# A change to a kernel

A Trainium2 kernel in Tile for eight cores. Each change is traced through the code before it is run; then its result is given, and at the end why.

## The inputs

From the reference program:

~~~python
D_MODEL = 1024
BATCH = 1
SEQ = 2048
DEPTH = 2
GRID_W = 64
CTX_LEN = 256
BRANCH_W = D_MODEL // 4
D_MIX = 4 * BRANCH_W
MLA_V_DIM = 64
MLA_HEADS = BRANCH_W // MLA_V_DIM
MLA_NOPE_DIM = 64
MLA_ROPE_DIM = 32
MLA_QK_DIM = MLA_NOPE_DIM + MLA_ROPE_DIM
MLA_Q_RANK = 192
MLA_KV_RANK = 128
GQA_HEAD_DIM = 64
GQA_HEADS = BRANCH_W // GQA_HEAD_DIM
GQA_KV_HEADS = GQA_HEADS // 2
CHUNK = 128
CM_GROUPS = 4
CM_GDIM = BRANCH_W // CM_GROUPS
FNET_GROUPS = 4
Q_BLOCK = 128
ROPE_THETA = 10000.0
EPS = 1e-6
IN_SPLITS = (
    MLA_Q_RANK, MLA_KV_RANK, MLA_ROPE_DIM, BRANCH_W,
    GQA_HEADS * GQA_HEAD_DIM, GQA_KV_HEADS * GQA_HEAD_DIM, GQA_KV_HEADS * GQA_HEAD_DIM, BRANCH_W,
    BRANCH_W, BRANCH_W, BRANCH_W,
    BRANCH_W, BRANCH_W,
)
IN_WIDTH = sum(IN_SPLITS)
SPLIT_IDX = tuple(sum(IN_SPLITS[: i + 1]) for i in range(len(IN_SPLITS) - 1))
kernel_name = "hybrid_parallel_groups_mla_gqa_gmlp_fnet_dit"
_drawn_inputs = setup_float32
def setup_float32(seed: int = 0) -> dict:
    key = jax.random.key(0)
    ks = jax.random.split(key, 24)
    f32 = jnp.float32
    def nrm(k, shape, scale):
        return jax.random.normal(k, shape, f32) * scale
    def gain(k, shape):
        return 1.0 + 0.02 * jax.random.normal(k, shape, f32)
    L, D = DEPTH, D_MODEL
    return {
        "x": nrm(ks[0], (BATCH, SEQ, D), 1.0),
        "c": nrm(ks[1], (BATCH, D), 1.0),
        "ctx": nrm(ks[2], (BATCH, CTX_LEN, D), 1.0),
        "c_ctx": nrm(ks[3], (D,), 1.0),
        "norm_g": gain(ks[4], (L, D)),
        "w_mod": nrm(ks[5], (L, D, 3 * D), 0.5 * D ** -0.5),
        "b_mod": nrm(ks[6], (L, 3 * D), 0.02),
        "w_in": nrm(ks[7], (L, D, IN_WIDTH), D ** -0.5),
        "mla_q_norm": gain(ks[8], (L, MLA_Q_RANK)),
        "mla_w_uq": nrm(ks[9], (L, MLA_Q_RANK, MLA_HEADS * MLA_QK_DIM), MLA_Q_RANK ** -0.5),
        "mla_kv_norm": gain(ks[10], (L, MLA_KV_RANK)),
        "mla_w_ukv": nrm(ks[11], (L, MLA_KV_RANK, MLA_HEADS * (MLA_NOPE_DIM + MLA_V_DIM)), MLA_KV_RANK ** -0.5),
        "mla_qn": gain(ks[12], (L, MLA_QK_DIM)),
        "mla_kn": gain(ks[13], (L, MLA_QK_DIM)),
        "gqa_qn": gain(ks[14], (L, GQA_HEAD_DIM)),
        "gqa_kn": gain(ks[15], (L, GQA_HEAD_DIM)),
        "cm_ln_g": gain(ks[16], (L, BRANCH_W)),
        "cm_ln_b": nrm(ks[17], (L, BRANCH_W), 0.02),
        "cm_w_s": nrm(ks[18], (L, CM_GROUPS, CHUNK, CHUNK), CHUNK ** -0.5),
        "cm_b_s": gain(ks[19], (L, CM_GROUPS, CHUNK)),
        "fnet_w": nrm(ks[20], (L, BRANCH_W, BRANCH_W), BRANCH_W ** -0.5),
        "w_out": nrm(ks[21], (L, D_MIX, D), D_MIX ** -0.5),
    }
def setup_float32(seed=0):
    import zlib
    import numpy as np
    out = dict(_drawn_inputs(seed))
    spreads = {}
    factors = {'ctx': 8.0,
     'c_ctx': 8.0,
     'norm_g': 7.781,
     'b_mod': 2.866,
     'mla_q_norm': 21.376,
     'mla_w_uq': 5.269,
     'mla_kv_norm': 24.051,
     'mla_qn': 8.0,
     'mla_kn': 8.0,
     'gqa_qn': 8.0,
     'gqa_kn': 8.0,
     'cm_ln_g': 8.0,
     'cm_ln_b': 8.0,
     'cm_b_s': 8.0}
    for name, (base, spread) in spreads.items():
        noise = np.random.default_rng([zlib.crc32(name.encode()), seed]).standard_normal(out[name].shape)
        drawn = base * np.exp(spread * noise) if base else spread * noise
        out[name] = __import__('jax').numpy.asarray(drawn.astype(out[name].dtype))
    for name, factor in factors.items():
        out[name] = (out[name] * factor).astype(out[name].dtype)
    return out
def setup_inputs():
    return {k: jnp.asarray(v).astype(jnp.bfloat16) for k, v in setup_float32(0).items()}
~~~

## The kernel

This version passes the check below. Parts that the changes do not touch are left out, as marked.

~~~python
import contextlib
import numpy as np
import ml_dtypes
import concourse.bass as bass
from concourse import mybir
BF = mybir.dt.bfloat16
F32 = mybir.dt.float32
HF = mybir.dt.float16
ALU = mybir.AluOpType
ACTF = mybir.ActivationFunctionType
AX = mybir.AxisListType
EPS = 1e-6
AXES = ("core_a", "core_b", "hbm")
GRP = [list(range(8))]
NT = 288
VW = 646
def input_shard_spec():
    return {
        "x": (None, AXES, None),
        "ctx": (None, AXES, None),
        "w_mod": (None, None, AXES),
        "b_mod": (None, AXES),
    }
def _bf(a):
    return np.ascontiguousarray(a).astype(ml_dtypes.bfloat16)
def _rot(d):
    r = np.zeros((d, d))
    h = d // 2
    for i in range(h):
        r[i, i + h] = -1.0
        r[i + h, i] = 1.0
    return r
def _consts():
    off, parts = {}, []
    pos = 0
    def add(name, a):
        nonlocal pos
        b = np.zeros((128, a.shape[1]))
        b[: a.shape[0]] = a
        off[name] = pos
        pos += a.shape[1]
        parts.append(b)
    add("ident", np.eye(128))
    rm = np.zeros((96, 96))
    rm[64:80, 64:80] = _rot(16)
    rm[80:96, 80:96] = _rot(16)
    add("rtm", rm.T)
    rg = np.zeros((128, 128))
    for i in range(4):
        rg[32 * i : 32 * i + 32, 32 * i : 32 * i + 32] = _rot(32)
    add("rtg", rg.T)
    ob = np.zeros((128, 128))
    ob[:64, :64] = 1
    ob[64:, 64:] = 1
    add("oblk", ob)
    add("ones", np.ones((128, 128)))
    i64 = np.arange(64)
    ang = 2 * np.pi * np.outer(i64, i64) / 64
    cc = np.kron(np.eye(2), np.cos(ang)) * (0.5 / 8)
    sc = np.kron(np.eye(2), -np.sin(ang)) * (0.5 / 8)
    add("cc", cc)
    add("sc", sc)
    return _bf(np.concatenate(parts, 1)), off, pos
def _rope_tabs():
    def tab(d, pos):
        inv = 10000.0 ** (-np.arange(0, d, 2) / d)
        a = pos[None, :] * inv[:, None]
        a = np.concatenate([a, a], 0)
        return np.cos(a), np.sin(a)
    tm = np.zeros((8, 96, 2, NT), np.float32)
    tg = np.zeros((8, 128, 2, NT), np.float32)
    tm[:, :, 0] = 1
    tg[:, :, 0] = 1
    for r in range(8):
        p = np.arange(256 * r, 256 * r + 256)
        row, col = p // 64, p % 64
        c1, s1 = tab(16, row)
        c2, s2 = tab(16, col)
        tm[r, 64:80, 0, :256], tm[r, 64:80, 1, :256] = c1, s1
        tm[r, 80:96, 0, :256], tm[r, 80:96, 1, :256] = c2, s2
        c1, s1 = tab(32, row)
        c2, s2 = tab(32, col)
        for o in (0, 64):
            tg[r, o : o + 32, 0, :256], tg[r, o : o + 32, 1, :256] = c1, s1
            tg[r, o + 32 : o + 64, 0, :256], tg[r, o + 32 : o + 64, 1, :256] = c2, s2
    return tm.reshape(8, 96, 2 * NT), tg.reshape(8, 128, 2 * NT)
def _dft_tabs():
    t = np.arange(2048).reshape(16, 128)
    out = np.zeros((8, 128, 8, 2, 2, 128), np.float32)
    outc = np.zeros((8, 128, 2, 2, 32), np.float32)
    tc_ = np.arange(256).reshape(2, 128)
    n = 1 / np.sqrt(2048.0)
    for r in range(8):
        for par in range(2):
            s = np.arange(256 * r + par, 256 * r + 256, 2)
            a = 2 * np.pi * ((t[:8, :, None] * s[None, None, :]) % 2048) / 2048
            out[r, :, :, par, 0] = np.cos(a).transpose(1, 0, 2) * n
            out[r, :, :, par, 1] = np.sin(a).transpose(1, 0, 2) * n
        s = np.arange(32 * r, 32 * r + 32)
        a = 2 * np.pi * ((tc_[:, :, None] * s[None, None, :]) % 256) / 256
        outc[r, :, :, 0] = np.cos(a).transpose(1, 0, 2) / 16
        outc[r, :, :, 1] = np.sin(a).transpose(1, 0, 2) / 16
    return _bf(out.reshape(8, 128, 4096)), _bf(outc.reshape(8, 128, 128))
def kernel(tc, ins, outs):
    nc = tc.nc
    ins = {k: v[tuple(slice(None) for _ in v.shape)] for k, v in ins.items()}
    cb_np, off, ncb = _consts()
    tm_np, tg_np = _rope_tabs()
    df_np, dfc_np = _dft_tabs()
    cb_d = nc.inline_tensor(cb_np, name="cb")
    tm_d = nc.inline_tensor(tm_np, name="tabm")
    tg_d = nc.inline_tensor(tg_np, name="tabg")
    df_d = nc.inline_tensor(df_np, name="dftx")
    dfc_d = nc.inline_tensor(dfc_np, name="dftc")
    idf_d = nc.inline_tensor(np.eye(48, dtype=np.float32), name="idf")
    ki_np = np.zeros((32, 8, 6, NT), np.float16)
    ki_np[0, :, 0:4] = 1
    ki_d = nc.inline_tensor(ki_np.reshape(32, 8 * 6 * NT), name="kinit")
    def D(t):
        return t[:] if not isinstance(t, bass.AP) else t
    with (
        tc.sbuf_pool(name="cst", bufs=1) as cst,
        tc.psum_pool(name="ps", bufs=1) as ps,
        contextlib.ExitStack() as es,
    ):
        st_es = contextlib.ExitStack()
        st = st_es.enter_context(tc.sbuf_pool(name="st", bufs=1))
        pid = nc.sync.partition_id()
        dma = nc.sync.dma_start
        def A(name="a"):
            return ps.tile([128, 512], F32, name="psa", tag="a", bufs=3)
        def MM():
            return ps.tile([128, 1024], F32, name="psm", tag="mm", bufs=2)
        def after(ins_, prev, sync=True):
            cl = mybir.DependencyClass.Sync if sync else mybir.DependencyClass.NoSync
            tc.add_manual_dep(ins_.ins, prev.ins.name, mybir.DependencyInfo(cl, mybir.DependencyReason.DATA), reason="order")
        vc0 = st.tile([16, 128], BF, name="vc0")
        dma(out=vc0[0:8, :], in_=ins["c"].rearrange("o (k p) -> (o k) p", p=128))
        dma(out=vc0[8:16, :], in_=ins["c_ctx"].rearrange("(k p) -> k p", p=128))
        cb = cst.tile([128, ncb], BF, name="cbs")
        dma(out=cb[:], in_=cb_d[:])
        wm = cst.tile([128, 2, 8, 384], BF, name="wm", tag="Vall")
        dma(out=wm[:, 0], in_=ins["w_mod"][0].rearrange("(k p) c -> p k c", p=128))
        bm = st.tile([2, 2, 384], BF, name="bm")
        dma(out=bm[:], in_=ins["b_mod"].partition_broadcast(2))
        xin = st.tile([128, 2, 1024], BF, name="xin")
        dma(out=xin[:], in_=ins["x"][0].rearrange("(h p) d -> p h d", p=128))
        cin = st.tile([32, 1024], BF, name="cin")
        dma(out=cin[:], in_=ins["ctx"][0])
        vr = st.tile([64, 128], BF, name="vr")
        nc.vector.memset(vr[:], 0.0)
        dma(out=vr[16:32, :], in_=ins["norm_g"].rearrange("l (k p) -> (l k) p", p=128))
        idf = cst.tile([48, 48], F32, name="idfs")
        dma(out=idf[:], in_=idf_d[:])
        dma(out=vr[32:34, :], in_=ins["mla_kv_norm"][:, :])
        dma(out=vr[34:36, :], in_=ins["mla_q_norm"][:, 0:128])
        dma(out=vr[36:38, 0:64], in_=ins["mla_q_norm"][:, 128:192])
        dma(out=vr[38:40, 0:96], in_=ins["mla_qn"][:, :])
        dma(out=vr[40:42, 0:96], in_=ins["mla_kn"][:, :])
# ... lines 160 to 162 left out
        WG = {"w0": (0, 352), "w1": (608, 512), "w2": (2144, 256), "w3": (352, 256), "w4": (1120, 1024), "w5": (2400, 256)}
        def load_w(l, names, W):
            for nm in names:
                c0, n = WG[nm]
                w = cst.tile([128, 8, n], BF, name=f"{nm}_{l}", tag=nm)
                if nm == "w0":
                    for d0, s0, n0 in ((224, 192, 128), (0, 0, 192), (192, 320, 32)):
                        dma(out=w[:, :, d0 : d0 + n0], in_=ins["w_in"][l, :, s0 : s0 + n0].rearrange("(k p) c -> p k c", p=128))
                else:
                    dma(out=w[:], in_=ins["w_in"][l, :, c0 : c0 + n].rearrange("(k p) c -> p k c", p=128))
                W[nm] = w
                if nm == "w0":
                    u = cst.tile([128, 2, 384], BF, name=f"wuq_{l}", tag="wuq")
                    dma(out=u[:, 0, :], in_=ins["mla_w_uq"][l, 0:128, :])
                    dma(out=u[0:64, 1, :], in_=ins["mla_w_uq"][l, 128:192, :])
                    W["uq"] = u
                    u = cst.tile([128, 512], BF, name=f"wukv_{l}", tag="wukv")
                    dma(out=u[:], in_=ins["mla_w_ukv"][l])
                    W["ukv"] = u
        def load_fw(l, W):
            fw = cst.tile([128, 2, 256], BF, name=f"fw_{l}", tag="fw")
            dma(out=fw[:], in_=ins["fnet_w"][l].rearrange("(k p) c -> p k c", p=128))
            W["fw"] = fw
        def load_wo(l):
            wo = cst.tile([128, 8, 1024], BF, name=f"wo_{l}", tag="w4")
            dma(out=wo[:], in_=ins["w_out"][l].rearrange("(k p) c -> p k c", p=128))
            return wo
        def C(nm, n, p=128, p_lo=0):
            return cb[p_lo:p, off[nm] : off[nm] + n]
        ident = C("ident", 128)
        ones = C("ones", 128)
        nc.scalar.preload_act_table_set("natural_log_exp_and_others")
        Kall = cst.tile([128, 8, 6, NT], HF, name="Kall", tag="Kall")
        Call = nc.dram_tensor("Call", [32, 8, VW + 256], BF, kind="Internal")
        Modd = [nc.dram_tensor(f"Modd{l}", [2, 8, 384], F32, kind="Internal") for l in range(2)]
        xk = cst.tile([96, 6, NT], HF, name="xk")
        xv = cst.tile([128, 2, VW], BF, name="xv")
        xc = cst.tile([32, VW + 256], BF, name="xc")
        qm = cst.tile([128, 4, NT], HF, name="qm")
        qg = cst.tile([128, 4, NT], HF, name="qg")
        nmz = cst.tile([128, 4, 2, 128], HF, name="nmz")
# ... lines 204 to 210 left out
        cps = ps.tile([128, 1024], BF, name="psb", tag="a", bufs=3)
        nc.tensor.transpose(out=cps[:, 0:16], in_=vc0[:, :], identity=C("ident", 16, 16))
        vcc = st.tile([128, 16], F32, name="vcc")
        nc.vector.tensor_copy(vcc[:], cps[:, 0:16])
        ce = st.tile([128, 16], F32, name="ce")
# ... lines 216 to 218 left out
        cs = st.tile([128, 2, 8], HF, name="cs")
        nc.vector.tensor_mul(cs[:].rearrange("p a k -> p (a k)"), ce[:], vcc[:])
        mods = cst.tile([2, 2, 384], F32, name="mods")
        modc = cst.tile([128, 2, 24, 2], F32, name="modc")
        Amod = cst.tile([128, 2, 2, 8], F32, name="Amod")
        vc_ = cst.tile([128, 64], F32, name="vcols")
        def mod_vec(l):
            mp = A()
            for k in range(8):
                nc.tensor.matmul(mp[0:2, 0:384], lhsT=cs[:, :, k], rhs=wm[:, l, k, :], start=k == 0, stop=k == 7)
            return nc.vector.tensor_add(mods[:, l, :], mp[0:2, 0:384], bm[:, l, :])
        def mod_send(l):
            with tc.collective(replica_groups=GRP, shared_outs=[Modd[l][:]], sems=1) as cc:
                (recv,) = cc.sems
                inc = cc.remote_dma_broadcast_einops(Modd[l][:], mods[:, l, :], remote_sem=recv, repeat="R p f -> S p R f")
                cc.wait_inc(recv, inc, acquire=[Modd[l][:]])
        def mod_cols(l, pool):
            mrow = pool.tile([48, 128], F32, name=f"mrow{l}", tag="mrow")
            nc.scalar.dma_start(out=mrow[:], in_=Modd[l][:].rearrange("c r (j p) -> (c r j) p", p=128))
            tp = A()
            nc.tensor.transpose(out=tp[:, 0:48], in_=mrow[:], identity=idf[:])
            nc.vector.tensor_copy(modc[:, l].rearrange("p j c -> p c j"), tp[:, 0:48].rearrange("p (c j) -> p c j", c=2))
            for cnd in range(2):
                nc.vector.scalar_tensor_tensor(
                    out=Amod[:, l, cnd, :], in0=modc[:, l, 8:16, cnd], scalar=1.0, in1=vc_[:, 16 + 8 * l : 24 + 8 * l], op0=ALU.add, op1=ALU.mult
                )
# ... lines 245 to 251 left out
        tabg = cst.tile([128, 2, NT], F32, name="tabgs")
        dma(out=tabg[:], in_=tg_d[bass.ds(pid, 1), :, :].rearrange("o p (a t) -> (o p) a t", a=2))
        tabm = cst.tile([96, 2, NT], F32, name="tabms")
        dma(out=tabm[:], in_=tm_d[bass.ds(pid, 1), :, :].rearrange("o p (a t) -> (o p) a t", a=2))
        load_w(0, ["w2", "w4"], W0)
        lng = cst.tile([128, 2, 256], BF, name="lng")
        dma(out=lng[:], in_=ins["cm_ln_g"].partition_broadcast(128))
        lnb = cst.tile([128, 2, 256], BF, name="lnb")
        dma(out=lnb[:], in_=ins["cm_ln_b"].partition_broadcast(128))
        dma(out=Kall[96:128].rearrange("p r h t -> p (r h t)"), in_=ki_d[:])
        p0 = (pid % 4) * 32
        cbs = cst.tile([1, 8, 128], BF, name="cbsr")
        dma(out=cbs[:], in_=ins["cm_b_s"].rearrange("l g p -> (l g p)").unsqueeze(0).rearrange("o (a p) -> o a p", p=128))
        cbc = cst.tile([1, 4, 32], BF, name="cbcr")
        dma(out=cbc[:], in_=ins["cm_b_s"][0:1, :, bass.ds(p0, 32)])
        load_w(0, ["w3", "w5"], W0)
        load_fw(0, W0)
        dfx = cst.tile([128, 8, 2, 256], BF, name="dfxs")
        dma(out=dfx[:], in_=df_d[bass.ds(pid, 1), :, :].rearrange("o p (a b t) -> (o p) a b t", a=8, b=2))
        dfc = cst.tile([128, 2, 64], BF, name="dfcs")
        dma(out=dfc[:], in_=dfc_d[bass.ds(pid, 1), :, :].rearrange("o p (a t) -> (o p) a t", a=2))
        xT = cst.tile([128, 8, NT], F32, name="xT")
        for k2 in range(4):
            tpx = ps.tile([128, 2, 512], BF, name="psb2", tag="a", bufs=3)
            for kk in range(2):
                k = 2 * k2 + kk
                for h in range(2):
                    nc.tensor.transpose(out=tpx[:, kk, h * 128 : h * 128 + 128], in_=xin[:, h, k * 128 : k * 128 + 128], identity=ident)
                nc.tensor.transpose(out=tpx[:, kk, 256:288], in_=cin[:, k * 128 : k * 128 + 128], identity=C("ident", 32, 32))
            if k2 % 2:
                nc.scalar.copy(xT[:, 2 * k2 : 2 * k2 + 2, :], tpx[:, :, 0:NT])
            else:
                nc.vector.tensor_copy(xT[:, 2 * k2 : 2 * k2 + 2, :], tpx[:, :, 0:NT])
        cps = ps.tile([128, 1024], BF, name="psb", tag="a", bufs=3)
        nc.tensor.transpose(out=cps[:, 0:64], in_=vr[:, :], identity=C("ident", 64, 64))
        nc.vector.tensor_copy(vc_[:], cps[:, 0:64])
        mod_cols(0, st)
        mod_vec(1)
        Vall = cst.tile([128, 8, 2 * VW], BF, name="Vall", tag="Vall")
        st_es.close()
        wk = es.enter_context(tc.sbuf_pool(name="wk", bufs=2, reuse_waits="tile"))
        cws = wk.tile([128, 8, 128], BF, name="cws", tag="t10", bufs=1)
        dma(out=cws[:], in_=ins["cm_w_s"].rearrange("l g p q -> p (l g) q"))
        cwc = wk.tile([32, 4, 128], BF, name="cwc", tag="att", bufs=1)
        dma(out=cwc[:], in_=ins["cm_w_s"][0, :, bass.ds(p0, 32), :].rearrange("g p q -> p g q"))
        def token_mix():
            wsT = cst.tile([128, 8, 128], BF, name="wsT")
            for g2 in range(2):
                tpw = ps.tile([128, 4, 128], BF, name="psb3", tag="a", bufs=3)
                for g in range(4):
                    nc.tensor.transpose(out=tpw[:, g, :], in_=cws[:, g2 * 4 + g, :], identity=ident)
                nc.vector.tensor_copy(wsT[:, g2 * 4 : g2 * 4 + 4, :], tpw[:])
            wsTc = wk.tile([128, 4, 32], BF, name="wsTc", bufs=1)
            tpw = ps.tile([128, 4, 32], BF, name="psb4", tag="a", bufs=3)
            for g in range(4):
                nc.tensor.transpose(out=tpw[:, g, :], in_=cwc[:, g, :], identity=C("ident", 32, 32))
            nc.vector.tensor_copy(wsTc[:], tpw[:])
            hot_np = np.zeros((8, 128, 2), np.float32)
# ... lines 310 to 312 left out
            hot = wk.tile([128, 2], F32, name="hots", bufs=1)
            dma(out=hot[:], in_=hot_d[bass.ds(pid, 1), :, :].rearrange("o p a -> (o p) a"))
            wsTn = cst.tile([128, 2, 4, 32], BF, name="wsTn")
            for n in range(2):
                nc.vector.tensor_scalar(wsTn[:, n, :, :], wsTc[:], hot[:, n : n + 1], None, op0=ALU.mult)
            return wsT, wsTn
        ET = mybir.EngineType
        norm = {}
        def sumsq(k):
            sq = wk.tile([128, NT], BF, name="sqx", tag="sqx", bufs=2)
            nc.scalar.activation(sq[:], xT[:, k, :], ACTF.Square)
            norm["sq", k] = sq
        def sumsq_mm(k):
            if k == 0:
                norm["ss"] = ps.tile([128, 512], F32, name="pss", tag="pv", bufs=1)
            nc.tensor.matmul(norm["ss"][:, 0:NT], lhsT=ones, rhs=norm.pop(("sq", k))[:], start=k == 0, stop=k == 7)
# ... lines 329 to 331 left out
        def layer(l, W):
            last = l == 1
            NQ = 256 if last else NT
            def gcol(i, n=128, lo=0):
                return vc_[lo:n, i : i + 1]
            sm = 96.0 ** -0.5
            sg = 64.0 ** -0.5
            gq = cst.tile([128, 2], F32, name=f"gq{l}", tag="gq")
            nc.vector.tensor_scalar_mul(gq[:, 0:1], gcol(38 + l), sm)
            nc.vector.tensor_scalar_mul(gq[:, 1:2], gcol(42 + l), sg)
            rx = wk.tile([128, NT], F32, name="rx", tag="rx", bufs=1)
            nc.scalar.activation(rx[:], norm["ss"][:, 0:NT], ACTF.Ln, bias=EPS, scale=1.0 / 1024)
            nc.scalar.activation(rx[:], rx[:], ACTF.Exp, scale=-0.5)
            hx = wk.tile([128, 8, NT], HF, name="hx", tag="hx", bufs=1)
            def proj(dst, w, c0, M, n=NT):
                for k in range(8):
                    nc.tensor.matmul(dst, lhsT=w[:, k, c0 : c0 + M], rhs=hx[:, k, 0:n], start=k == 0, stop=k == 7)
# ... lines 349 to 351 left out
            for k in range(8):
                tx = wk.tile([128, NT], F32, name="tx", tag="tx", bufs=2)
# ... lines 354 to 364 left out
            def hn_s(P, m, n, gain, tabx, s):
                g = dict(P=P, m=m, n=n)
                g["tab"] = tab = wk.tile([P, 2, m, NT], HF, name="tab", tag="pt", bufs=4)
                g["sq"] = wk.tile([P, m, NT], BF, name="sqh", tag="sq", bufs=2)
                nc.scalar.activation(g["sq"][:, :, 0:n], s, ACTF.Square)
                for i in range(2):
                    nc.vector.scalar_tensor_tensor(out=tab[:, i, :, 0:n], in0=s, scalar=gain, in1=tabx[:, i, 0:n].unsqueeze(1).broadcast_to([P, m, n]), op0=ALU.mult, op1=ALU.mult)
                return g
            def hn_n(g):
                P, m, n = g["P"], g["m"], g["n"]
                g["rs"] = wk.tile([P, m, NT], F32, name="rs_", tag="rs_", bufs=2)
                for j in range(m):
                    p = A()
                    nc.tensor.matmul(p[:, 0:n], lhsT=C("ones", 128, P) if P == 96 else C("oblk", 128), rhs=g["sq"][:, j, 0:n], start=True, stop=True)
                    nc.scalar.activation(g["rs"][:, j, 0:n], p[0:P, 0:n], ACTF.Ln, bias=EPS, scale=1.0 / (96 if P == 96 else 64))
                nc.scalar.activation(g["rs"][:, :, 0:n], g["rs"][:, :, 0:n], ACTF.Exp, scale=-0.5)
            def hn_r(g, out):
                P, m, n, tab = g["P"], g["m"], g["n"], g["tab"]
                rot = MM()[0:P, :].rearrange("p (m t) -> p m t", m=2)
                for j in range(m):
                    nc.tensor.matmul(rot[:, j, 0:n], lhsT=C("ident", P, P), rhs=tab[:, 0, j, 0:n], start=True, stop=False)
                    nc.tensor.matmul(rot[:, j, 0:n], lhsT=C("rtm", 96, 96) if P == 96 else C("rtg", 128), rhs=tab[:, 1, j, 0:n], start=False, stop=True)
                out(rot[:, 0:m, 0:n], g["rs"][:, :, 0:n])
            sqkv = wk.tile([128, NT], BF, name="sqkv", tag="sqs")
# ... lines 389 to 392 left out
            rkv = wk.tile([128, NT], F32, name="rkv", tag="rkv", bufs=1)
            nc.scalar.activation(rkv[:], sskv[:, 0:NT], ACTF.Ln, bias=EPS, scale=1.0 / 128)
            nc.scalar.activation(rkv[:], rkv[:], ACTF.Exp, scale=-0.5)
            kr = wk.tile([96, NT], HF, name="kr", tag="kr", bufs=1)
            nc.vector.tensor_copy(kr[64:96, :], pcr[64:96, 512 : 512 + NT])
            ckvn = wk.tile([128, NT], HF, name="ckvn", tag="ckvn", bufs=1)
            nc.vector.scalar_tensor_tensor(out=ckvn[:], in0=pkv[:, 0:NT], scalar=gcol(32 + l), in1=rkv[:], op0=ALU.mult, op1=ALU.mult)
            sqcq = wk.tile([128, 2, NT], BF, name="sqcq", tag="sqcq", bufs=1)
            cqs = wk.tile([128, 2, NT], F32, name="cqs", tag="cqs", bufs=1)
            nc.scalar.copy(cqs[:, 0, 0:NQ], pcr[:, 0:NQ])
            nc.vector.tensor_copy(cqs[0:64, 1, 0:NQ], pcr[0:64, 512 : 512 + NQ])
            def tok_f(ti):
                t0, tn = ((0, 128), (128, 128), (256, 32))[ti]
                pf = A()
                for k in range(8):
                    nc.tensor.matmul(pf[0:tn, 0:256], lhsT=hx[:, k, t0 : t0 + tn], rhs=W["w2"][:, k, :], start=k == 0, stop=k == 7)
                dst = xv[:, ti, 390:646] if ti < 2 else xc[:, 390:646]
                nc.scalar.copy(dst, pf[0:tn, 0:256])
            v1w = W["ukv"][:].rearrange("p (h c) -> p h c", h=4)[:, :, 64:128]
            def tok_v(ti):
                t0, tn = ((0, 128), (128, 128), (256, 32))[ti]
                p = A()
                for k in range(8):
                    nc.tensor.matmul(p[0:tn, 256:384], lhsT=hx[:, k, t0 : t0 + tn], rhs=W["w1"][:, k, 384:512], start=k == 0, stop=k == 7)
                nc.tensor.matmul(p[0:tn, 0:256], lhsT=ckvn[:, t0 : t0 + tn], rhs=v1w, start=True, stop=True)
                dst = xv[:, ti, 0:390] if ti < 2 else xc[:, 0:390]
                nc.vector.tensor_copy(dst.rearrange("p (h c) -> p h c", c=65)[:, :, 0:64], p[0:tn, 0:384].rearrange("p (h c) -> p h c", c=64))
            vn = wk.tile([128, 2, 256], BF, name="vn", tag="vn", bufs=1)
            mv = wk.tile([128, 3, 2], F32, name="mv", tag="mv", bufs=1)
            rs = wk.tile([128, 3], F32, name="rs", tag="rs", bufs=1)
            def tok_vn(ti):
# ... lines 424 to 427 left out
                st = wk.tile([128, 6], F32, name="st", tag="st")
# ... lines 429 to 432 left out
                z = wk.tile([128, 256], BF, name="z", tag="z")
# ... lines 434 to 437 left out
            def k1_s(h0):
                p = MM()
                for j in range(2):
                    h = h0 + j
                    nc.tensor.matmul(p[0:64, j * 512 : j * 512 + NT], lhsT=W["ukv"][:, h * 128 : h * 128 + 64], rhs=ckvn[:], start=True, stop=True)
                    nc.tensor.matmul(p[64:96, j * 512 : j * 512 + NT], lhsT=cb[64:96, off["ident"] + 64 : off["ident"] + 96], rhs=kr[64:96, :], start=True, stop=True)
                return hn_s(96, 2, NT, gcol(40 + l, 96), tabm, p[0:96, :].rearrange("p (m t) -> p m t", m=2)[:, :, 0:NT])
            def out_k1(h0):
                return lambda t1, rr: nc.vector.tensor_mul(xk[:, h0 : h0 + 2, :], t1, rr)
            def out_k2(t1, rr):
                nc.vector.tensor_mul(xk[0:64, 4, :], t1[0:64, 0, :], rr[0:64, 0, :])
                nc.vector.tensor_mul(xk[0:64, 5, :], t1[64:128, 0, :], rr[64:128, 0, :])
# ... lines 450 to 464 left out
            if not last:
                tok_f(2)
                tok_vn(2)
            sh_outs = [Kall[0:96].rearrange("p r h t -> p r (h t)"), Vall[:], Call[:]]
            with tc.collective(replica_groups=GRP, shared_outs=[Kall[:], Vall[:], Call[:]], sems=3) as cc:
                incs = []
                for src, dst, sem in (
                    (xk[:].rearrange("p h t -> p (h t)"), sh_outs[0], cc.sems[0]),
                    (xv[:].rearrange("p h t -> p (h t)"), sh_outs[1], cc.sems[1]),
                    (xc[:], sh_outs[2], cc.sems[2]),
                ):
                    incs.append(cc.remote_dma_broadcast_einops(dst, src, remote_sem=sem, repeat="R p f -> S p R f"))
                for sem, inc, acq in zip(cc.sems, incs, (Kall, Vall, Call)):
                    cc.wait_inc(sem, inc, acquire=[acq[:]])
            Kc = wk.tile([128, 6, 256], HF, name="Kc", tag="Kc", bufs=1)
            nc.gpsimd.tensor_copy(Kc[:].rearrange("p h (r t) -> p h r t", r=8), Kall[:, :, :, 256:288].rearrange("p r h t -> p h r t"))
            vcx = wk.tile([128, 2, VW + 256], BF, name="vcx", tag="vcx", bufs=1)
            for i in range(4):
# ... lines 483 to 486 left out
            rcq = wk.tile([128, NT], F32, name="rcq", tag="rkv", bufs=1)
            nc.scalar.activation(rcq[:, 0:NQ], sscq[:, 0:NQ], ACTF.Ln, bias=EPS, scale=1.0 / 192)
            nc.scalar.activation(rcq[:, 0:NQ], rcq[:, 0:NQ], ACTF.Exp, scale=-0.5)
            cqn = wk.tile([128, 2, NT], HF, name="cqn", tag="cqn", bufs=1)
# ... lines 491 to 495 left out
            def q1_s(h0):
                p = MM()
                for j in range(2):
                    h = h0 + j
                    nc.tensor.matmul(p[0:96, j * 512 : j * 512 + NQ], lhsT=W["uq"][:, 0, h * 96 : h * 96 + 96], rhs=cqn[:, 0, 0:NQ], start=True, stop=False)
                    nc.tensor.matmul(p[0:96, j * 512 : j * 512 + NQ], lhsT=W["uq"][0:64, 1, h * 96 : h * 96 + 96], rhs=cqn[0:64, 1, 0:NQ], start=False, stop=True)
                return hn_s(96, 2, NQ, gq[0:96, 0:1], tabm, p[0:96, :].rearrange("p (m t) -> p m t", m=2)[:, :, 0:NQ])
            def q2_s():
                p = MM()
                for j in range(2):
                    proj(p[:, j * 512 : j * 512 + NQ], W["w1"], 128 * j, 128, NQ)
                return hn_s(128, 2, NQ, gq[:, 1:2], tabg, p[:].rearrange("p (m t) -> p m t", m=2)[:, :, 0:NQ])
            def out_q1(h0):
                return lambda t1, rr: nc.vector.tensor_mul(qm[0:96, h0 : h0 + 2, 0:NQ], t1, rr)
            def out_q2(t1, rr):
                qv = qg[0:64].rearrange("p (a b) t -> p a b t", b=2)
                nc.vector.tensor_mul(qv[:, :, 0, 0:NQ], t1[0:64], rr[0:64])
                nc.vector.tensor_mul(qv[:, :, 1, 0:NQ], t1[64:128], rr[64:128])
            uT = wk.tile([128, 2, NT], BF, name="uT", tag="uT", bufs=1)
            def u_step(j):
                p = A()
                proj(p[:, 0:NQ], W["w4"], 256 + 128 * j, 128, NQ)
                nc.scalar.copy(uT[:, j, 0:NQ], p[:, 0:NQ])
            M12 = wk.tile([128, 2, 2, 256], BF, name="M12", tag="t11", bufs=1)
            def m12_step(i):
                p = A()
                nc.tensor.matmul(p[:, 0:256], lhsT=C("cc", 128), rhs=W["fw"][:, i, :], start=True, stop=True)
                nc.tensor.matmul(p[:, 256:512], lhsT=C("sc", 128), rhs=W["fw"][:, i, :], start=True, stop=True)
                nc.vector.tensor_copy(M12[:, i, :, :], p[:].rearrange("p (a c) -> p a c", a=2))
# ... lines 525 to 539 left out
            G = wk.tile([128, 8, NT], BF, name="G", tag="G", bufs=1)
            yT = wk.tile([128, 8, NT], BF, name="yT", tag="yT", bufs=1)
            def gate(i):
                wn, c0 = (("w3", 0), ("w4", 0), ("w4", 768), ("w5", 0))[i // 2]
                p = MM()
                proj(p[:, 0:NQ], W[wn], c0 + 128 * (i % 2), 128, NQ)
                th = wk.tile([128, NT], BF, name="th", tag="us")
                nc.scalar.activation(th[:, 0:NQ], p[:, 0:NQ], ACTF.Tanh, scale=0.5)
                nc.vector.scalar_tensor_tensor(out=G[:, i, 0:NQ], in0=th[:, 0:NQ], scalar=1.0, in1=p[:, 0:NQ], op0=ALU.add, op1=ALU.mult)
            def cm(j):
                wsT = mix["w"][0]
                p = A()
                for half in range(2):
                    for gg in range(2):
                        g = 2 * j + gg
                        o = p[64 * gg : 64 * gg + 64, half * 128 : half * 128 + 128]
                        nc.tensor.matmul(o, lhsT=vn[:, half, g * 64 : g * 64 + 64], rhs=wsT[:, l * 4 + g, :], start=True, stop=False)
                        nc.tensor.matmul(o, lhsT=C("ones", 64, 1), rhs=cbs[:, l * 4 + g, :], start=False, stop=True)
                us = wk.tile([128, NT], BF, name="us", tag="us")
                nc.vector.scalar_tensor_tensor(out=us[:, 0:256], in0=p[:, 0:256], scalar=0.5, in1=uT[:, j, 0:256], op0=ALU.mult, op1=ALU.mult)
                nc.vector.tensor_mul(yT[:, 4 + j, 0:256], us[:, 0:256], G[:, 4 + j, 0:256])
            def mixw():
                mix["w"] = token_mix()
            def vx(kt):
                R, half = kt // 2, kt % 2
                return Vall[:, R, half * VW : half * VW + VW]
            def kvh(h):
                return h if h < 4 else 4 + (h - 4) // 2
            def k_pass2(h, kt):
                if kt < 16:
                    R, half = kt // 2, kt % 2
                    return Kall[:, R, kvh(h), half * 128 : half * 128 + 128]
                n = kt - 16
                return Kc[:, kvh(h), n * 128 : n * 128 + 128]
            def qa(h):
                return (qm[:, h, :], 96) if h < 4 else (qg[:, h - 4, :], 64)
            def vh(h, kt):
                o = kvh(h) * 65
                if kt < 16:
                    return vx(kt)[:, o : o + 65]
                return vcx[:, kt - 16, o : o + 65]
            mxs, pts = {}, {}
            pvt = ps.tile([128, 3, 2, 65], F32, name="psv", tag="pv", bufs=1)
            att = wk.tile([128, 2, 512], BF, name="att", tag="att", bufs=1)
            def p1(h, c):
                q, _ = qa(h)
                if c == 0:
                    mxs[h] = wk.tile([128, 2, 5], F32, name="mx", tag="mx")
                mx = mxs[h]
                if c < 4:
                    for half in range(2):
                        p = A()
                        nc.tensor.matmul(p[:], lhsT=q[:, half * 128 : half * 128 + 128], rhs=Kall[:, 2 * c : 2 * c + 2, kvh(h), 0:256], start=True, stop=True)
                        nc.vector.tensor_reduce(mx[:, half, c : c + 1], p[:], axis=AX.X, op=ALU.max)
                else:
# ... lines 595 to 598 left out
                    P = 96 if h < 4 else 64
                    nc.vector.tensor_reduce(nmz[:, 2 * (h // 4) + h % 2, :, P], mx[:], axis=AX.X, op=ALU.max, negate=True)
            def row(h):
                q, P = qa(h)
                rowp = A()
                for half in range(2):
                    nc.tensor.matmul(rowp[:, half * 128 : half * 128 + 128], lhsT=nmz[:, 2 * (h // 4) + h % 2, half, :], rhs=ident, start=True, stop=True)
                nc.scalar.copy(q[P : P + 1, 0:256], rowp[P : P + 1, 0:256])
            def p2(h, c):
                q, _ = qa(h)
                m = 4 if c < 4 else 2
                pt = wk.tile([128, 4, 256], BF, name="pt", tag="pt", bufs=4)
                pts[h, c] = pt
                p = MM()
                for j in range(m):
                    nc.tensor.matmul(p[:, j * 256 : j * 256 + 256], lhsT=k_pass2(h, 4 * c + j), rhs=q[:, 0:256], start=True, stop=True)
                nc.scalar.activation(pt[:, 0:m, :], p[:, 0 : 256 * m].rearrange("p (a b) -> p a b", b=256), ACTF.Exp)
            def pv(h, c):
                pt = pts.pop((h, c))
                o = pvt[:, h % 3, :, :]
                for half in range(2):
                    for j in range(4 if c < 4 else 2):
                        kt = 4 * c + j
                        nc.tensor.matmul(o[:, half, :], lhsT=pt[:, j, half * 128 : half * 128 + 128], rhs=vh(h, kt), start=kt == 0 and half == 0, stop=kt == 17 and half == 1)
                if c == 4:
                    rec = wk.tile([128, 2, 1], F32, name="rec", tag="rec")
                    nc.vector.reciprocal(rec[:], o[:, :, 64:65])
                    nc.vector.tensor_mul(att[:, :, h * 64 : h * 64 + 64], o[:, :, 0:64], rec[:].broadcast_to([128, 2, 64]))
            def fin(i):
                tpo = ps.tile([128, 256], BF, name="psf", tag="a", bufs=3)
                for half in range(2):
                    nc.tensor.transpose(out=tpo[:, half * 128 : half * 128 + 128], in_=att[:, half, i * 128 : i * 128 + 128], identity=ident)
                nc.vector.tensor_mul(yT[:, i, 0:256], tpo[:], G[:, i, 0:256])
            FE = wk.tile([128, 4, 2, 256], BF, name="FE", tag="hx", bufs=1)
            AB = wk.tile([128, 2, 2, 256], BF, name="AB", tag="t10", bufs=1)
            fv = Vall[:].rearrange("p r (h c) -> p r h c", h=2)[:, :, :, 390:646]
            dft = {}
            def fold():
                nc.vector.tensor_add(FE[:], fv[:, 0:4], fv[:, 4:8])
                nc.vector.tensor_sub(fv[:, 4:8], fv[:, 0:4], fv[:, 4:8])
            def dft_step(i):
                if i == 0:
                    dft["p"] = MM()
                ct, par, q = i // 4, (i // 2) % 2, i % 2
                for kt in range(4 * q, 4 * q + 4):
                    src = FE[:, kt // 2, kt % 2, :] if par == 0 else fv[:, 4 + kt // 2, kt % 2, :]
                    nc.tensor.matmul(dft["p"][:, ct * 512 + par * 256 : ct * 512 + par * 256 + 256], lhsT=src[:, ct * 128 : ct * 128 + 128], rhs=dfx[:, kt, par, :], start=kt == 0, stop=kt == 7)
            def dft_out():
                for ct in range(2):
                    nc.scalar.copy(AB[:, ct].rearrange("p m (s two) -> p two m s", two=2), dft["p"][:, ct * 512 : ct * 512 + 512].rearrange("p (two m s) -> p two m s", two=2, m=2))
            def dft_fin(j):
                p = A()
                i = 0
                for ct in range(2):
                    for m in range(2):
                        nc.tensor.matmul(p[:, 0:256], lhsT=M12[:, ct, m, j * 128 : j * 128 + 128], rhs=AB[:, ct, m, :], start=i == 0, stop=i == 3)
                        i += 1
                nc.vector.tensor_mul(yT[:, 6 + j, 0:256], p[:, 0:256], G[:, 6 + j, 0:256])
            cx = {}
            def ctx_s1(hb):
                p = A()
                for i in range(4):
                    h = 4 * hb + i
                    q, P = qa(h)
                    nc.tensor.matmul(p[32 * i : 32 * i + 32, 0:256], lhsT=q[:, 256:288], rhs=Kc[:, kvh(h), :], start=True, stop=True)
                cx[hb] = wk.tile([128, 1], HF, name="nmc", tag="nm")
                nc.vector.tensor_reduce(cx[hb][:], p[:, 0:256], axis=AX.X, op=ALU.max, negate=True)
            def ctx_row(hb):
                rowp = A()
                P = 96 if hb == 0 else 64
                nc.tensor.matmul(rowp[P : P + 1, 0:128], lhsT=cx[hb][:], rhs=ident, start=True, stop=True)
                dst = (qm if hb == 0 else qg)[P : P + 1, :, 256:288]
                nc.vector.tensor_copy(dst, rowp[P : P + 1, 0:128].rearrange("p (h t) -> p h t", h=4))
            def ctx_s2():
                p = A()
                for h in range(8):
                    q, P = qa(h)
                    for n in range(2):
                        o = (h * 2 + n) * 32
                        nc.tensor.matmul(p[:, o : o + 32], lhsT=k_pass2(h, 16 + n), rhs=q[:, 256:288], start=True, stop=True)
                cx["pt"] = wk.tile([128, 16, 32], BF, name="ptc", tag="ptc", bufs=1)
                nc.scalar.activation(cx["pt"][:], p[:].rearrange("p (a b) -> p a b", b=32), ACTF.Exp)
                cx["att"] = wk.tile([32, 512], BF, name="attc", tag="attc", bufs=1)
            def ctx_pv(hb):
                pvc = A()
                pvv = pvc[0:32, 0:260].rearrange("p (h c) -> p h c", c=65)
                for i in range(4):
                    h = 4 * hb + i
                    for n in range(2):
                        nc.tensor.matmul(pvv[:, i, :], lhsT=cx["pt"][:, h * 2 + n, :], rhs=vh(h, 16 + n), start=n == 0, stop=n == 1)
                rec = wk.tile([32, 4, 1], F32, name="recc", tag="recc")
                nc.vector.reciprocal(rec[:], pvv[:, :, 64:65])
                nc.vector.tensor_mul(cx["att"][:, hb * 256 : hb * 256 + 256].rearrange("p (h c) -> p h c", c=64), pvv[:, :, 0:64], rec[:].broadcast_to([32, 4, 64]))
            def ctx_tr():
                tpc = ps.tile([128, 4, 32], BF, name="psc", tag="a", bufs=3)
                for i in range(4):
                    nc.tensor.transpose(out=tpc[:, i, :], in_=cx["att"][:, i * 128 : i * 128 + 128], identity=C("ident", 32, 32))
                nc.vector.tensor_mul(yT[:, 0:4, 256:288], tpc[:], G[:, 0:4, 256:288])
            def ctx_cm(j):
                p = A()
                for gg in range(2):
                    g = 2 * j + gg
                    o = p[64 * gg : 64 * gg + 64, 0:32]
                    for n in range(2):
                        nc.tensor.matmul(o, lhsT=vcx[:, n, VW + g * 64 : VW + 64 + g * 64], rhs=mix["w"][1][:, n, g, :], start=n == 0, stop=False)
                    nc.tensor.matmul(o, lhsT=C("ones", 64, 1), rhs=cbc[:, g, :], start=False, stop=True)
                us = wk.tile([128, NT], BF, name="us", tag="us")
                nc.vector.scalar_tensor_tensor(out=us[:, 0:32], in0=p[:, 0:32], scalar=0.5, in1=uT[:, j, 256:288], op0=ALU.mult, op1=ALU.mult)
                nc.vector.tensor_mul(yT[:, 4 + j, 256:288], us[:, 0:32], G[:, 4 + j, 256:288])
            def ctx_f1():
                cx["AB"] = wk.tile([128, 2, 64], BF, name="ABc", tag="ABc", bufs=1)
                p = A()
                for ct in range(2):
                    for kt in range(2):
                        nc.tensor.matmul(p[:, ct * 64 : ct * 64 + 64], lhsT=vcx[:, kt, 390 + ct * 128 : 518 + ct * 128], rhs=dfc[:, kt, :], start=kt == 0, stop=kt == 1)
                nc.vector.tensor_copy(cx["AB"][:].rearrange("p a b -> p (a b)"), p[:, 0:128])
            def ctx_f2():
                p = A()
                for j in range(2):
                    i = 0
                    for ct in range(2):
                        for m in range(2):
                            nc.tensor.matmul(p[:, j * 32 : j * 32 + 32], lhsT=M12[:, ct, m, j * 128 : j * 128 + 128], rhs=cx["AB"][:, ct, m * 32 : m * 32 + 32], start=i == 0, stop=i == 3)
                            i += 1
                nc.vector.tensor_mul(yT[:, 6:8, 256:288], p[:, 0:64].rearrange("p (a b) -> p a b", a=2), G[:, 6:8, 256:288])
            extra = {i: [lambda i=i: gate(i)] for i in range(7)}
            extra[7] = [lambda: gate(7)]
            extra[10] = [lambda: cm(0)]
            extra[13] = [lambda: cm(1)]
            for i in range(8):
                extra[41 + i] = [lambda i=i: dft_step(i)]
            extra[40] = [fold]
            extra[49] = [dft_out]
            extra[50] = [lambda: dft_fin(0), lambda: dft_fin(1)]
            if not last:
                extra[9] = [mixw]
                extra[12] = [lambda: ctx_s1(0)]
                extra[14] = [lambda: ctx_s1(1), lambda: ctx_row(0)]
                extra[16] = [lambda: ctx_row(1)]
                extra[18] = [ctx_s2]
                extra[21] = [lambda: ctx_pv(0)]
                extra[23] = [lambda: ctx_pv(1)]
                extra[26] = [ctx_tr]
                extra[28] = [lambda: ctx_cm(0)]
                extra[31] = [lambda: ctx_cm(1)]
                extra[33] = [ctx_f1]
                extra[36] = [ctx_f2]
            if True:
                for s in range(51):
                    if s < 40:
                        p1(s // 5, s % 5)
                    if s >= 5 and s % 5 == 0 and s <= 40:
                        row(s // 5 - 1)
                    if 0 <= s - 7 < 40:
                        p2((s - 7) // 5, (s - 7) % 5)
                    if 0 <= s - 9 < 40:
                        pv((s - 9) // 5, (s - 9) % 5)
                    for fn in extra.get(s, ()):
                        fn()
                    t = s - 10 - 9
                    if t >= 0 and t % 10 == 1:
                        fin(t // 10)
                fin(3)
            if not last:
                nc.scalar.preload_act_table_set("natural_log_exp_and_others")
            wo = load_wo(l)
            xo = None
            if last:
                xo = wk.tile([128, 8, 256], BF, name="xo", tag="hx", bufs=1)
            for d in range(8):
                p = A()
                for k in range(8):
                    nc.tensor.matmul(p[:, 0:NQ], lhsT=wo[:, k, d * 128 : d * 128 + 128], rhs=yT[:, k, 0:NQ], start=k == 0, stop=k == 7)
                gtx = modc[:, l, 16 + d, 0:1]
                dst = xo[:, d, :] if last else xT[:, d, 0:256]
                nc.vector.scalar_tensor_tensor(out=dst, in0=p[:, 0:256], scalar=gtx, in1=xT[:, d, 0:256], op0=ALU.mult, op1=ALU.add)
                if not last:
                    nc.vector.scalar_tensor_tensor(out=xT[:, d, 256:288], in0=p[:, 256:288], scalar=modc[:, l, 16 + d, 1:2], in1=xT[:, d, 256:288], op0=ALU.mult, op1=ALU.add)
                    sumsq(d)
                    if d:
                        sumsq_mm(d - 1)
                        if d == 7:
                            sumsq_mm(7)
            return xo
        with tc.manual_schedule(engines={ET.PE, ET.DVE, ET.Activation}):
            layer(0, W0)
        mod_send(1)
        mod_cols(1, wk)
        W1 = {}
        load_w(1, list(WG), W1)
        load_fw(1, W1)
        with tc.manual_schedule(engines={ET.PE, ET.DVE, ET.Activation}):
            xo = layer(1, W1)
        xtm = wk.tile([128, 2, 1024], BF, name="xtm", tag="G", bufs=1)
        for h in range(2):
            tpo = ps.tile([128, 8, 128], BF, name="pso", tag="a", bufs=3)
            for d in range(8):
                nc.tensor.transpose(out=tpo[:, d, :], in_=xo[:, d, h * 128 : h * 128 + 128], identity=ident)
            nc.vector.tensor_copy(xtm[:, h, :], tpo[:].rearrange("p a b -> p (a b)"))
        ov = outs[0][0].rearrange("(r h p) d -> p r h d", r=8, h=2)
        oall = [cst.tile([128, 8, 1024], BF, name="oall0", tag="Kall"), cst.tile([128, 8, 1024], BF, name="oall1", tag="Vall")]
        with tc.collective(replica_groups=GRP, shared_outs=[o[:] for o in oall], sems=2) as cc:
            for h in range(2):
                inc = cc.remote_dma_broadcast_einops(oall[h][:], xtm[:, h, :], remote_sem=cc.sems[h], repeat="R p f -> S p R f")
                cc.wait_inc(cc.sems[h], inc, acquire=[oall[h][:]])
        for h in range(2):
            for r in range(0, 8, 2):
                dma(out=ov[:, r : r + 2, h], in_=oall[h][:, r : r + 2, :])
~~~

## The check

Each version is built for the chip and then run in the instruction-level simulator with its race detector on. The run must end, and the outputs must be finite and agree with the reference within bounds. A version can fail by a data race, a semaphore race, a deadlock, NaN or inf, wrong values, a read of memory that it has not written, or a refusal by the build. The simulator fills memory that was never written with NaN and refuses most reads of bytes that still belong to an earlier tile. Tile gives a tile its slot at its first write; tiles of one tag take their slots in the order in which the code first writes them, while other ready work may be reordered; a deadlock over slots is found when the kernel is built.

## Change 1, to the kernel above

~~~diff
--- before.py
+++ after.py
@@ -3,6 +3,8 @@
 import ml_dtypes
 import concourse.bass as bass
 from concourse import mybir
+from concourse.libnrt import PhysicalAddress
+from concourse.replica_groups import get_dma_mask_from_physical, logical_to_physical_core_id
 BF = mybir.dt.bfloat16
 F32 = mybir.dt.float32
 HF = mybir.dt.float16
@@ -762,9 +764,17 @@
             if not last:
                 nc.scalar.preload_act_table_set("natural_log_exp_and_others")
             wo = load_wo(l)
-            xo = None
+            xo, xtm = None, []
             if last:
                 xo = wk.tile([128, 8, 256], BF, name="xo", tag="hx", bufs=1)
+            def to_tokens(i):
+                t = wk.tile([128, 2, 256], BF, name="xtm", tag="xtm", bufs=4)
+                tpo = ps.tile([128, 2, 256], BF, name="pso", tag="mm", bufs=2)
+                for h in range(2):
+                    for d in range(2):
+                        nc.tensor.transpose(out=tpo[:, h, d * 128 : d * 128 + 128], in_=xo[:, 2 * i + d, h * 128 : h * 128 + 128], identity=ident)
+                nc.scalar.copy(t[:], tpo[:])
+                xtm.append(t)
             for d in range(8):
                 p = A()
                 for k in range(8):
@@ -779,7 +789,11 @@
                         sumsq_mm(d - 1)
                         if d == 7:
                             sumsq_mm(7)
-            return xo
+                elif d % 2 == 0 and d:
+                    to_tokens(d // 2 - 1)
+                elif d == 7:
+                    to_tokens(3)
+            return xtm
         with tc.manual_schedule(engines={ET.PE, ET.DVE, ET.Activation}):
             layer(0, W0)
         mod_send(1)
@@ -788,19 +802,23 @@
         load_w(1, list(WG), W1)
         load_fw(1, W1)
         with tc.manual_schedule(engines={ET.PE, ET.DVE, ET.Activation}):
-            xo = layer(1, W1)
-        xtm = wk.tile([128, 2, 1024], BF, name="xtm", tag="G", bufs=1)
-        for h in range(2):
-            tpo = ps.tile([128, 8, 128], BF, name="pso", tag="a", bufs=3)
-            for d in range(8):
-                nc.tensor.transpose(out=tpo[:, d, :], in_=xo[:, d, h * 128 : h * 128 + 128], identity=ident)
-            nc.vector.tensor_copy(xtm[:, h, :], tpo[:].rearrange("p a b -> p (a b)"))
+            xtm = layer(1, W1)
         ov = outs[0][0].rearrange("(r h p) d -> p r h d", r=8, h=2)
-        oall = [cst.tile([128, 8, 1024], BF, name="oall0", tag="Kall"), cst.tile([128, 8, 1024], BF, name="oall1", tag="Vall")]
-        with tc.collective(replica_groups=GRP, shared_outs=[o[:] for o in oall], sems=2) as cc:
-            for h in range(2):
-                inc = cc.remote_dma_broadcast_einops(oall[h][:], xtm[:, h, :], remote_sem=cc.sems[h], repeat="R p f -> S p R f")
-                cc.wait_inc(cc.sems[h], inc, acquire=[oall[h][:]])
-        for h in range(2):
-            for r in range(0, 8, 2):
-                dma(out=ov[:, r : r + 2, h], in_=oall[h][:, r : r + 2, :])
+        oA = cst.tile([128, 3, 8, 512], BF, name="oA", tag="Kall")
+        oB = cst.tile([128, 8, 512], BF, name="oB", tag="Vall")
+        land = [oA[:, 0], oA[:, 1], oA[:, 2], oB[:]]
+        with tc.collective(replica_groups=GRP, shared_outs=[oA[:], oB[:]], sems=4) as cc:
+            for arm in tc.SwitchCoreId([ET.Pool, ET.SP]):
+                me = arm.logical % 8
+                root = PhysicalAddress.from_phys(logical_to_physical_core_id(arm.logical - me, arm.node_id_4), node_id=arm.node_id_4)
+                mask = get_dma_mask_from_physical(int(arm) % 128, root.phys)
+                for i in range(4):
+                    cc.remote_dma(land[i][:, me, :], xtm[i][:].rearrange("p h c -> p (h c)"), remote_sem=cc.sems[i], pid=root.pnc, routing_id=root.rid, dma_engine_mask=mask)
+                if me == 0:
+                    n = sum(
+                        get_dma_mask_from_physical(logical_to_physical_core_id(arm.logical + r, arm.node_id_4), root.phys).bit_count() for r in range(8)
+                    )
+                    for i in range(4):
+                        cc.wait_inc(cc.sems[i], n, acquire=[land[i]])
+                    for i in range(4):
+                        dma(out=ov[:, :, :, i * 256 : i * 256 + 256], in_=land[i].rearrange("p r (h c) -> p r h c", h=2))
~~~

### Trace

1. The hunks in order.
- Imports: `PhysicalAddress`, `get_dma_mask_from_physical`, `logical_to_physical_core_id`.
- In `layer`: list `xtm`, and helper `to_tokens(i)` with a wk tag `xtm` (bufs=4, [128,2,256] BF, 1024 B each) and a PSUM tile `pso` under tag `mm`. It does four PE transposes and one ScalarE copy.
- In the `d` loop: two `elif` arms call `to_tokens`, and the return value changes.
- Tail: the old transposes, the old `xtm` (tag `G`), `oall0/1`, the broadcast and 8 output DMAs go. `oA` (tag `Kall`), `oB` (tag `Vall`), a per-core switch, `cc.remote_dma` on four semaphores, and waits and output DMAs on `me == 0` only come in.

2. Control flow of the `d` loop. The new `elif d % 2 == 0 and d:` stands at the indentation of `if not last:`, so it runs only for layer 1. At d=0 and d=1 there is no call. d=2 calls `to_tokens(0)`, reading `xo[:, 0..1]`; d=4 gives i=1; d=6 gives i=2, reading 4 and 5. d=7 fails the first test, and `elif d == 7` gives i=3, reading 6 and 7. Each `xo[:, d, :]` is written by `scalar_tensor_tensor(out=dst, ...)` of an earlier or the same trip, before the call in code order. Layer 0 has `xo = None` but never calls the helper, and its return value is not used. All 8 blocks are covered once.

3. Operands of the transposes. `in_=xo[:, 2*i+d, h*128 : h*128+128]` is [128,128] BF, `identity` is BF, and the output is a BF PSUM tile. The Trainium skill's PSUM page has a 2-byte transpose write pairs of slots as whole words. Here each run is 128 elements, unit step, starting at byte offsets 0, 256, 512 and 768, so every pair is an aligned word. All four lie in one 1 KiB range of one bank. A transpose clears the bank's bits, but nothing in that bank accumulates, so the clearing is harmless. `nc.scalar.copy(t[:], tpo[:])` reads PSUM and writes SBUF, which is legal for ScalarE.

4. PSUM slots. Tag `a` holds three 2 KiB banks, `mm` two 4 KiB slots, `pv` one bank: 3 + 4 + 1 = 8. `pso` takes 1 KiB of an existing `mm` slot, so no bank is added. Can the four `pso` tiles close a cycle under `manual_schedule`? The last `mm` user before is `dft["p"]`, read by `dft_out` at s=49, ahead of this loop. `to_tokens(2)` needs the slot of `to_tokens(0)`, which its own ScalarE copy frees, and that copy needs only PE work issued earlier. PE at d=2 waits for DVE to finish d=1, which needs only matmuls of d=1. No edge goes backwards.

5. SBUF. The old `xtm` lay in tag `G`, whose size `G` sets at 4608 B, so its removal saves nothing. The new tag adds 4 × 1024 = 4096 B. The growth is material, so the printed tiles are added.
- cst, weights: w0 5632, w1 8192, w2, w3 and w5 4096 each, w4 16384, wuq 1536, wukv 1024, fw 1024, giving 46080.
- cst, large and exchange tiles: Kall 27648, Vall 20672, xk 3456, xv 2592, xc 1824, qm and qg 4608, nmz 2048, giving 62848.
- cst, the rest: cb 1728, idf 192, mods 3072, modc/Amod/vc_ 768, tabs 4608, lng/lnb 2048, cbs 2048, cbc 256, dfx 8192, dfc 256, xT 9216, wsT and wsTn 2560, gq 32, giving 34976. The cst sum is 143904.
- wk, with 32 B rounding: t10 2048, att 2048, wsTc 256, hots 32, sqx 1152, rx 1152, hx 4608, tx 2304, pt 9216, sq 2304, rs_ 4608, sqs 1152, rkv 1152, kr and ckvn 1152, sqcq 1152, cqs 2304, vn 1024, mv/rs/st 128, z 1024, Kc 3072, vcx 3616, cqn 1152, uT 1152, t11 2048, G 4608, yT 4608, us 1152, mx/rec/nm/recc 320, ptc 1024, attc 1024, ABc 256, mrow 1024. That is 63872, and 67968 with the new tag.
The total is 211872 B. The skill's SBUF page gives about 208 KiB usable, so about 1,000 B are left. Left-out lines could hold small tiles, so the margin is thin; the printed lines fit.

6. Landing buffers. `oA` is 3·8·512·2 = 24576 B in a 27648 B slot; `oB` is 8192 B in 20672 B. Kall's last readers are `p1` and `k_pass2` of layer 1; Vall's are `pv` and the `dft_step` reads of `fv`. Could another core write into core 0's Kall while core 0 still reads it? Both tiles are named in `shared_outs=[oA[:], oB[:]]`, the same construct by which layer 1's exchange overwrites the Kall that layer 0 read. The handshake goes by that declaration, not by the form of the send.

7. Semaphores. Four, one per block i. Each core sends block i once to `land[i][:, me, :]` on the root, with `remote_sem=cc.sems[i]` and mask from its own physical id to the root. Core 0 waits for `n`, the sum of mask bit counts over r = 0..7, using `arm.logical + r`; with me = 0 that covers exactly the senders, itself included. No two blocks share a semaphore, so a late engine of block 0 cannot be replaced by an early one of block 1. Does one increment per mask bit match what `cc.remote_dma` posts? The skill's DMA page has each participating engine post a +1, which agrees in form with a bit count; the builder's own count is not printed. On cores 1 to 7 no `wait_inc` stands and no block arrives, so no missing block can hang them.

8. Indices of the gather. `xtm[i]` as p (h c) is [128,512] and matches `land[i][:, me, :]`. Core `me` owns tokens 256·me to 256·me+255, with h the half. The output view `ov` is p, r, h, d; `ov[:, :, :, i*256 : i*256+256]` is [128,8,2,256], and `land[i]` rearranged has the same shape. For i=3 the columns are 768 to 1023. All 8·2·128·1024 elements are written by core 0.

9. Reads of landing data. The output DMAs of core 0 come after all four `wait_inc(..., acquire=[land[i]])`, in the same arm. Each `land` part is complete before it is read, and no part overlaps another.

10. Removed writes. Formerly every core wrote the whole output; now cores 1 to 7 write none. Does something read their copy? `input_shard_spec` covers inputs only, and no printed line reads `outs` or declares how outputs are collected. If every core's copy were compared, unwritten memory would show. The code picks the group's logical core 0 explicitly, and a result replicated eight times needs only one copy. The question is not closed by the printed lines, and it stays the largest doubt.

11. Weighing. Arithmetic, slots, transposes and semaphore counts close. Remaining risks are the untouched outputs of seven cores (ending as unwritten memory or NaN) and the thin margin of SBUF. The riskiest new access is the remote write into core 0's Kall slot, closed by `shared_outs=[oA[:], oB[:]]` and the waits for `n`. The forecast is a pass.

Verdict before the run: it passes the check (chance of passing: 68 in 100).

### Result

The version passed the check.

## Why change 1 passed

A near version read memory that it had not written, or went out of bounds:

~~~text
concourse.bass_interp.WorkerFailure: Worker process crashed during simulation: 2 (exit code 1), 3 (exit code 1), 4 (exit code 1), 6 (exit code 1), 7 (exit code 1), 8 (exit code 1)
Worker 2 raised RuntimeError: Attempt to read data for sbuf tensor oA_3585 (id: 336) accessed memory that's potentially conflicting with
- Kall_133 (line 197, id: 14)
(The other workers' errors are in this exception's `raised`, and on stderr.)
~~~

From that version to this one:

~~~diff
--- before.py
+++ after.py
@@ -809,5 +809,5 @@
         land = [oA[:, 0], oA[:, 1], oA[:, 2], oB[:]]
         with tc.collective(replica_groups=GRP, shared_outs=[oA[:], oB[:]], sems=4) as cc:
-            for arm in tc.SwitchCoreId([ET.Pool]):
+            for arm in tc.SwitchCoreId([ET.Pool, ET.SP]):
                 me = arm.logical % 8
                 root = PhysicalAddress.from_phys(logical_to_physical_core_id(arm.logical - me, arm.node_id_4), node_id=arm.node_id_4)
@@ -821,4 +821,4 @@
                     for i in range(4):
                         cc.wait_inc(cc.sems[i], n, acquire=[land[i]])
-        for i in range(4):
-            dma(out=ov[:, :, :, i * 256 : i * 256 + 256], in_=land[i].rearrange("p r (h c) -> p r h c", h=2))
+                    for i in range(4):
+                        dma(out=ov[:, :, :, i * 256 : i * 256 + 256], in_=land[i].rearrange("p r (h c) -> p r h c", h=2))
~~~

The place where it could most easily break is the output read on the seven cores that receive nothing. Every block goes to the group's root: `root` is built from `arm.logical - me`, and `cc.remote_dma(land[i][:, me, :], ...)` names `root.pnc`. On the other cores nothing is written into `oA` or `oB`, and those tiles reuse the slots of tags `Kall` and `Vall`.

The near version ran `dma(out=ov[:, :, :, i * 256 : i * 256 + 256], ...)` after the switch, on every core. A read after the join waits for the largest count that any arm announced, and the join pads the other arms up to it, so nothing held the reads on cores where no block lands. Its message says that a read of `oA_3585` touched memory "potentially conflicting with" `Kall_133`. The message names both tiles: a core without landed data read bytes that were still Kall's. That fits the rule given under the check, that bytes still belonging to an earlier tile may not be read.

Six workers are listed as crashed, and only worker 2's error is printed. That the others failed alike is likely.

This version moves the four DMAs under `if me == 0:`, after `cc.wait_inc(cc.sems[i], n, acquire=[land[i]])`. The wait itself executes nothing. It makes the root's later reads of each `land[i]` wait for the announced count. `ET.SP` joins the switch, likely because `dma` is `nc.sync.dma_start` and now stands in the arm. The pass also shows that output from the root alone satisfies the check.

On a chip. No chip run of this version is shown, and a pass in the simulator leaves that open.

The trace in hindsight. The forecast was right. Steps 9 and 10 decide it: the output DMAs stand "in the same arm" as the waits, and cores 1 to 7 "write none". The trace did not say what the guard prevents, a read of Kall's bytes on a core where nothing landed; it named the remote write into Kall's slot as riskiest instead. Step 5's sums recount to 211872 B with about 1,000 B left. Step 6's statement that the handshake goes by `shared_outs` was a guess about the builder. Step 7 left the per-bit increment count open. The pass settles for the checker that SBUF fits, that the announced counts are met, and that outputs written by the root alone are accepted.

To carry over. When an all-core broadcast becomes a gather to one core, check that every read of the landing buffer stands under the same core condition as its wait, since on the other cores nothing lands in it; here that tile's bytes still belong to the earlier tile of the tag.
